# A change to a kernel

A Trainium2 kernel in Tile. Each change is traced through the code before it is run; then its result is given, and at the end why.

## The inputs

From the reference program:

~~~python
D_MODEL = 2048
BATCH = 1
SEQ = 256
DEPTH = 2
DEC_BATCH = 8
DEC_SEQ = 8
PAST_LEN = 2048
PAGE_SIZE = 128
GLA_HEADS = 4
GLA_KEY_DIM = D_MODEL // 2
GLA_VAL_DIM = D_MODEL
GLA_HEAD_K = GLA_KEY_DIM // GLA_HEADS
GLA_HEAD_V = GLA_VAL_DIM // GLA_HEADS
GLA_GATE_RANK = 16
GLA_GATE_TAU = 16.0
GLA_CHUNK = 64
GLA_IN_WIDTH = 2 * GLA_KEY_DIM + 2 * GLA_VAL_DIM + GLA_GATE_RANK
SG_WIDTH = D_MODEL
SG_GROUPS = 8
SG_GROUP_DIM = SG_WIDTH // SG_GROUPS
SG_CHUNK = 128
D_FF = 4 * D_MODEL
N_MIXERS = 2
N_GLA = (DEPTH + 1) // 2
N_SG = DEPTH // 2
DEEPNORM_ALPHA = (2.0 * DEPTH) ** 0.25
DEEPNORM_BETA = (8.0 * DEPTH) ** -0.25
LN_EPS = 1e-5
HEAD_NORM_EPS = 1e-6
kernel_name = "gla_gmlp_hybrid_deepnorm_step"
_drawn_inputs = setup_inputs
def setup_inputs(seed: int = 0) -> dict:
    key = jax.random.key(seed)
    ks = jax.random.split(key, 24)
    nrm = lambda k, shape, s: jax.random.normal(k, shape, jnp.float32) * s
    return {
        "x_prompt": nrm(ks[0], (BATCH, SEQ, D_MODEL), 1.0),
        "x_sample": nrm(ks[1], (DEC_BATCH, DEC_SEQ, D_MODEL), 1.0),
        "state_gla": nrm(ks[2], (N_GLA, DEC_BATCH, GLA_HEADS, GLA_HEAD_K, GLA_HEAD_V), 1.0),
        "gla_w_in": nrm(ks[3], (N_GLA, D_MODEL, GLA_IN_WIDTH), D_MODEL ** -0.5),
        "gla_w_gate": nrm(ks[4], (N_GLA, GLA_GATE_RANK, GLA_KEY_DIM), GLA_GATE_RANK ** -0.5),
        "gla_b_gate": nrm(ks[5], (N_GLA, GLA_KEY_DIM), 0.1),
        "gla_norm_g": 1.0 + nrm(ks[6], (N_GLA, GLA_HEADS, GLA_HEAD_V), 0.02),
        "gla_w_out": nrm(ks[7], (N_GLA, GLA_VAL_DIM, D_MODEL), GLA_VAL_DIM ** -0.5 * DEEPNORM_BETA),
        "sg_w_in": nrm(ks[8], (N_SG, D_MODEL, 2 * SG_WIDTH), D_MODEL ** -0.5),
        "sg_b_in": nrm(ks[9], (N_SG, 2 * SG_WIDTH), 0.02),
        "sg_v_norm_g": 1.0 + nrm(ks[10], (N_SG, SG_WIDTH), 0.02),
        "sg_v_norm_b": nrm(ks[11], (N_SG, SG_WIDTH), 0.02),
        "sg_w_spatial": nrm(ks[12], (N_SG, SG_GROUPS, SG_CHUNK, SG_CHUNK), SG_CHUNK ** -0.5),
        "sg_b_spatial": 1.0 + nrm(ks[13], (N_SG, SG_GROUPS, SG_CHUNK), 0.02),
        "sg_w_out": nrm(ks[14], (N_SG, SG_WIDTH, D_MODEL), SG_WIDTH ** -0.5 * DEEPNORM_BETA),
        "mlp_w1": nrm(ks[15], (DEPTH, D_MODEL, D_FF), D_MODEL ** -0.5),
        "mlp_w2": nrm(ks[16], (DEPTH, D_FF, D_MODEL), D_FF ** -0.5 * DEEPNORM_BETA),
        "ln1_g": 1.0 + nrm(ks[17], (DEPTH, D_MODEL), 0.02),
        "ln1_b": nrm(ks[18], (DEPTH, D_MODEL), 0.02),
        "ln2_g": 1.0 + nrm(ks[19], (DEPTH, D_MODEL), 0.02),
        "ln2_b": nrm(ks[20], (DEPTH, D_MODEL), 0.02),
    }
def setup_inputs(seed=0):
    import zlib
    import numpy as np
    out = dict(_drawn_inputs(seed))
    spreads = {}
    factors = {'gla_norm_g': 22.099, 'sg_v_norm_g': 8.079, 'sg_v_norm_b': 8.262, 'sg_b_spatial': 26.13}
    for name, (base, spread) in spreads.items():
        noise = np.random.default_rng([zlib.crc32(name.encode()), seed]).standard_normal(out[name].shape)
        drawn = base * np.exp(spread * noise) if base else spread * noise
        out[name] = __import__('jax').numpy.asarray(drawn.astype(out[name].dtype))
    for name, factor in factors.items():
        out[name] = (out[name] * factor).astype(out[name].dtype)
    return out
~~~

## The kernel

This version passes the check below.

~~~python
from contextlib import ExitStack
import concourse.bass as bass
import concourse.tile as tile
from concourse import mybir
from concourse._compat import with_exitstack
from concourse.masks import make_identity
F32 = mybir.dt.float32
F32R = mybir.dt.float32r
I32 = mybir.dt.int32
AF = mybir.ActivationFunctionType
ALU = mybir.AluOpType
AX = mybir.AxisListType
P = 128
D = 2048
KT = D // P
TP = 256
DB, DS = 8, 8
T = TP + DB * DS
TW = T + 2
H = 4
DK, DV = 256, 512
CH = 64
NCH = TP // CH
ALPHA = (2.0 * 2) ** 0.25
LN_EPS = 1e-5
HEAD_EPS = 1e-6
TAU = 16.0
UK = 4
UN = 256
NU = KT // UK
V_BG, V_NG = 0, 8
V_L1G, V_L1B, V_L2G, V_L2B = 24, 56, 88, 120
V_SB, V_SG, V_SBB = 152, 184, 200
V_N = 216
class Ring:
    def __init__(self, pool, tag):
        self.pool, self.tag = pool, tag
class Side:
    def __init__(self, steps, units):
        self.steps, self.units = list(steps), units
    def __call__(self):
        n = -(-len(self.steps) // max(self.units, 1))
        self.units -= 1
        for _ in range(n):
            self.steps.pop(0)()
    def flush(self):
        while self.steps:
            self.steps.pop(0)()
@with_exitstack
def step_kernel(ctx: ExitStack, tc: tile.TileContext, A):
    nc = tc.nc
    uid = [0]
    def nm(s):
        uid[0] += 1
        return f"{s}_{uid[0]}"
    cp = ctx.enter_context(tc.tile_pool(name="cp", bufs=1))
    big = ctx.enter_context(tc.tile_pool(name="big", bufs=1))
    wraw = ctx.enter_context(tc.tile_pool(name="wraw", bufs=3))
    wa = ctx.enter_context(tc.tile_pool(name="wa", bufs=4))
    mm = ctx.enter_context(tc.tile_pool(name="mm", bufs=4, space=bass.MemoryType.PSUM))
    gls = ExitStack()
    gl = gls.enter_context(tc.tile_pool(name="gl", bufs=4, space=bass.MemoryType.PSUM))
    mx = None
    rings = [Ring(wa, "a")]
    turn = [0]
    banks = [0]
    units = [0]
    def mmtile(n=T):
        if mx is not None:
            banks[0] = (banks[0] + 1) % 6
        return (mx if banks[0] > 3 else mm).tile([P, n], F32, tag="mm", name=nm("mm"), padded_shape=[P, 512])
    def gltile(n=512):
        return gl.tile([P, n], F32, tag="gl", name=nm("gl"), padded_shape=[P, 512])
    vec = cp.tile([P, V_N], F32, tag="vec", name="vec")
    nc.gpsimd.dma_start(vec[:], A["vec"])
    ident = cp.tile([P, P], F32, tag="ident", name="ident")
    make_identity(nc, ident[:])
    ones = cp.tile([P, P], F32, tag="ones", name="ones")
    nc.vector.memset(ones[:], 1.0)
    ones_r = cp.tile([P, P], F32R, tag="ones_r", name="ones_r")
    nc.vector.memset(ones_r[:].bitcast(F32), 1.0)
    eps_l = cp.tile([P, 1], F32, tag="epsl", name="eps_l")
    nc.vector.memset(eps_l[:], LN_EPS)
    eps_h = cp.tile([P, 1], F32, tag="epsh", name="eps_h")
    nc.vector.memset(eps_h[:], HEAD_EPS)
    def col(c):
        return vec[:, c : c + 1]
    def unit(w, row0, q, col0, ring):
        raw = wraw.tile([P, UK, UN], F32, tag="raw", name=nm("raw"))
        src = w[row0 // (UK * P) + q, col0 // UN]
        hi = ring.pool.tile([P, UK, UN], F32R, tag="h" + ring.tag, name=nm("wh"))
        lo = ring.pool.tile([P, UK, UN], F32R, tag="l" + ring.tag, name=nm("wl"))
        units[0] += 1
        step = 2 if units[0] <= 2 else UK
        for k in range(0, UK, step):
            ks = slice(k, k + step)
            nc.sync.dma_start(raw[:, ks, :], src[:, ks, :])
            nc.scalar.copy(hi[:, ks, :], raw[:, ks, :])
            nc.vector.tensor_sub(lo[:, ks, :], raw[:, ks, :], hi[:, ks, :].bitcast(F32))
        return hi, lo
    def next_ring():
        turn[0] += 1
        return rings[turn[0] % len(rings)]
    def mm3(ps, wh, wl, kk, n, rh, rl, k, c0, cn, first, last):
        s = slice(n * P, (n + 1) * P)
        x_h, x_l = rh[:, k, c0 : c0 + cn], rl[:, k, c0 : c0 + cn]
        nc.tensor.matmul(ps, wl[:, kk, s], x_h, start=first, stop=False)
        nc.tensor.matmul(ps, wh[:, kk, s], x_l, start=False, stop=False)
        nc.tensor.matmul(ps, wh[:, kk, s], x_h, start=False, stop=last)
    def group(w, row0, cols, rh, rl, evict, side=None, width=T, before=None):
        ps = [mmtile(width) for _ in range(2 * len(cols))]
        for q in range(NU):
            if before is not None:
                before(q)
            for i, c in enumerate(cols):
                wh, wl = unit(w, row0, q, c, next_ring())
                for n in range(2):
                    for kk in range(UK):
                        k = q * UK + kk
                        mm3(ps[2 * i + n][:], wh, wl, kk, n, rh, rl, k, 0, width, k == 0, k == KT - 1)
                if side is not None:
                    side()
        for n in range(2 * len(cols)):
            evict(n, ps[n])
    def rsqrt(out, src, scale, eps, eps_t, pool):
        w = pool.tile([P, T], F32, tag="nw", name=nm("nw"), bufs=1)
        y = pool.tile([P, T], F32, tag="ny", name=nm("ny"), bufs=1)
        nc.scalar.activation(y[:], src, AF.Abs_reciprocal_sqrt, bias=eps_t[:], scale=scale)
        nc.vector.tensor_scalar(w[:], src, -0.5 * scale, -0.5 * eps, op0=ALU.mult, op1=ALU.add)
        nc.vector.tensor_mul(w[:], w[:], y[:])
        nc.vector.tensor_mul(w[:], w[:], y[:])
        nc.vector.scalar_tensor_tensor(out, w[:], 1.5, y[:], op0=ALU.add, op1=ALU.mult)
    lp = l2 = z = None
    w_in = A["gla_w_in"]
    C_Q, C_K, C_V, C_R = 0, H * DK, 2 * H * DK, 2 * H * DK + H * DV
    def bigtile(tag, dt, name):
        return (lp if tag == "b1" else big).tile([P, KT, TW], dt, tag=tag, name=nm(name))
    def parts(pair, name):
        return bigtile(pair + "0", F32R, name + "h"), bigtile(pair + "1", F32R, name + "l")
    xh, xl = parts("a", "x")
    o_all = bigtile("b0", F32, "o_all")
    gst = ExitStack()
    gp = gst.enter_context(tc.tile_pool(name="gp", bufs=1))
    g2 = gst.enter_context(tc.tile_pool(name="g2", bufs=2))
    g3 = gst.enter_context(tc.tile_pool(name="g3", bufs=4))
    xT = A["xT"].rearrange("(k p) t -> p k t", p=P)
    def load_x(q):
        for k in range(4 * q, 4 * q + 4, 2):
            ks = slice(k, k + 2)
            raw = g3.tile([P, 2, DV], F32, tag="st", name=nm("xr"))
            xr = raw[:, :, 0:T]
            (nc.sync if q else nc.scalar).dma_start(xr, xT[:, ks, :])
            nc.scalar.copy(xh[:, ks, 0:T], xr)
            nc.vector.tensor_sub(xl[:, ks, 0:T], xr, xh[:, ks, 0:T].bitcast(F32))
    wgr = gp.tile([P, 2, TP], F32, tag="sq", name="wgr")[:, 0, :].rearrange("p (k n) -> p k n", n=16)
    nc.gpsimd.dma_start(wgr, A["gla_w_low"])
    wgr2 = g3.tile([P, 2, DV], F32, tag="st", name="wgr2")[:].rearrange("p a b -> p (a b)")
    for i in range(6):
        nc.gpsimd.dma_start(wgr2[16 * i : 16 * (i + 1), :], A["gla_w_gate"])
    wg2 = gp.tile([96, H * DK], F32R, tag="wg2", name="wg2")
    nc.scalar.copy(wg2[:], wgr2[0:96])
    nc.vector.tensor_sub(wg2[64:96, :], wgr2[64:96], wg2[64:96, :].bitcast(F32))
    smask = gp.tile([P, T], F32, tag="smask", name="smask")
    nc.vector.memset(smask[:], 1.0)
    nc.vector.memset(smask[:, 0:TP:CH], 0.0)
    nc.vector.memset(smask[:, TP:T:DS], 0.0)
    W0, W1 = TP, TP - P
    mf = gp.tile([P, DV], F32, tag="os", name="mf")[:, 0 : W0 + W1]
    nc.gpsimd.memset(mf, 1.0)
    for c0, w in ((0, W0), (W0, W1)):
        nc.gpsimd.affine_select(out=mf[:, c0 : c0 + w], in_=mf[:, c0 : c0 + w], compare_op=ALU.is_ge, fill=0.0,
                                base=0, pattern=[[1, w]], channel_multiplier=-1)
    mask_p = gp.tile([P, W0 + W1], I32, tag="maskp", name="mask_p")
    nc.vector.tensor_copy(mask_p[:], mf)
    ms2 = []
    for c in range(2):
        m = gp.tile([P, 4, DS], F32, tag=f"ms{c}", name=f"ms{c}")
        nc.gpsimd.memset(m[:], 1.0)
        nc.gpsimd.affine_select(out=m[:], in_=m[:], compare_op=ALU.is_ge, fill=0.0, base=-DS * c,
                                pattern=[[-32, 4], [0, DS]], channel_multiplier=1)
        nc.gpsimd.affine_select(out=m[:], in_=m[:], compare_op=ALU.is_ge, fill=0.0, base=DS * c,
                                pattern=[[32, 4], [1, DS]], channel_multiplier=-1)
        ms2.append(m)
    nc.vector.tensor_add(ms2[0][:], ms2[0][:], ms2[1][:])
    mask_s = gp.tile([P, 4, DS], I32, tag="masks", name="mask_s")
    nc.vector.tensor_copy(mask_s[:], ms2[0][:])
    scp = gp.tile([P, W0 + W1], F32, tag="scp", name="scp")
    nc.gpsimd.memset(scp[:], 0.0)
    scs = gp.tile([P, 2, 32], F32, tag="scs", name="scs")
    nc.gpsimd.memset(scs[:], 0.0)
    scst = gp.tile([P, 2, P], F32R, tag="scst", name="scst")
    nc.gpsimd.memset(scst[:].bitcast(F32), 0.0)
    QW = P + DS
    qm = gp.tile([P, 2, DB * QW], F32R, tag="qm", name="qm")
    nc.gpsimd.memset(qm[:].bitcast(F32), 0.0)
    fac = gp.tile([P, 2, 9], F32, tag="fac", name="fac")
    nc.vector.memset(fac[:], 1.0)
    glow = gp.tile([96, T], F32R, tag="glow", name="glow")
    def low_gate():
        wgp = []
        for i in range(2):
            t = g3.tile([P, 2, DV], F32R, tag="st", name=nm("wgp"))
            v = t[:].rearrange("p a (b c) -> p (a b) c", c=P)
            nc.vector.memset(t[:].bitcast(F32), 0.0)
            ks = slice(8 * i, 8 * i + 8)
            v3 = v[:, :, 0:96].rearrange("p k (c h n) -> p k c h n", c=3, h=2)
            w3 = wgr[:, ks, :].unsqueeze(2).to_broadcast([P, 8, 3, 16])
            nc.scalar.copy(v3[:, :, :, 0, :], w3)
            nc.vector.tensor_sub(v3[:, :, :, 1, :], w3, v3[:, :, :, 0, :].bitcast(F32))
            wgp.append(v)
        ps = gltile(T)
        for k in range(KT):
            lhs = wgp[k // 8][:, k % 8, :]
            nc.tensor.matmul(ps[:], lhs, xl[:, k, 0:T], start=(k == 0), stop=False)
            nc.tensor.matmul(ps[:], lhs, xh[:, k, 0:T], start=False, stop=(k == KT - 1))
        nc.scalar.copy(glow[:], ps[0:96, :])
        nc.vector.tensor_sub(glow[32:64, :], ps[32:64, :], glow[32:64, :].bitcast(F32))
    S0 = A["state"]
    SO = A["o_state_s"]
    def bc4(ap):
        return ap.rearrange("p (b o t) -> p b o t", b=DB, o=1)
    def chunks(ap):
        return ap.rearrange("p (n w) -> p n w", w=CH)
    class Head:
        def __init__(hd, h):
            hd.h = h
            hd.eb, hd.ei, hd.ee = {}, {}, {}
        def tiles(hd):
            hd.qd = gp.tile([P, 2, T], F32, tag="qd", name=nm("qd"))
            hd.qx = gp.tile([P, 2, 5 * CH], F32, tag="qx", name=nm("qx"))
            hd.kip = gp.tile([P, 2, TP], F32, tag="kip", name=nm("kip"))
            hd.kte = gp.tile([P, 2, T], F32, tag="kte", name=nm("kte"))
            hd.kis = gp.tile([P, 2, DB, 4, DS], F32, tag="kis", name=nm("kis"))
            hd.ktp = gp.tile([P, 2, DK], F32, tag="ktp", name=nm("ktp"))
            hd.kts = gp.tile([P, 2, DK], F32R, tag="kts", name=nm("kts"))
            hd.vtp = gp.tile([P, 2, DV], F32, tag="vtp", name=nm("vtp"))
            hd.vts = gp.tile([P, 2, DV], F32R, tag="vts", name=nm("vts"))
        def gate_logits(hd):
            hd.dec = g2.tile([P, 2, NCH + DB], F32, tag="dec", name=nm("dec"))
            for kt in range(2):
                hd.eb[kt] = g2.tile([P, T], F32, tag="eb", name=nm("eb"))
                hd.ei[kt] = g2.tile([P, T], F32, tag="ei", name=nm("ei"))
                f = 2 * hd.h + kt
                ps = gltile(T)
                nc.tensor.matmul(ps[:], wg2[:, f * P : (f + 1) * P], glow[:], start=True, stop=True)
                nc.scalar.activation(hd.eb[kt][:], ps[:], AF.Abs, bias=col(V_BG + f))
                nc.vector.tensor_scalar(hd.ei[kt][:], ps[:], col(V_BG + f), 0.0, op0=ALU.add, op1=ALU.min)
            for kt in range(2):
                nc.scalar.activation(hd.eb[kt][:], hd.eb[kt][:], AF.Exp, scale=-1.0)
        def gate_sums(hd):
            hd.b = {}
            for kt in range(2):
                g, mn = hd.eb[kt], hd.ei[kt]
                hd.b[kt] = b = g2.tile([P, T], F32, tag="b", name=nm("b"))
                hd.ee[kt] = ee = g2.tile([P, T], F32, tag="ee", name=nm("ee"))
                nc.scalar.activation(g[:], g[:], AF.Ln, bias=1.0)
                nc.vector.tensor_sub(mn[:], mn[:], g[:])
                nc.vector.tensor_tensor_scan(b[:], smask[:], mn[:], 0.0, op0=ALU.mult, op1=ALU.add)
                for c0, n, w in ((0, NCH, CH), (TP, DB, DS)):
                    v = b[:, c0 : c0 + n * w].rearrange("p (n w) -> p n w", w=w)
                    nc.vector.tensor_sub(
                        ee[:, c0 : c0 + n * w].rearrange("p (n w) -> p n w", w=w),
                        v[:, :, w - 1 : w].to_broadcast([P, n, w]),
                        v,
                    )
        def gate_decays(hd):
            for kt in range(2):
                eb, ei, ee, b = hd.eb[kt], hd.ei[kt], hd.ee[kt], hd.b[kt]
                nc.scalar.activation(eb[:], b[:], AF.Exp, scale=1.0 / TAU)
                nc.scalar.activation(ei[:], b[:], AF.Exp, scale=-1.0 / TAU)
                nc.scalar.activation(ee[:], ee[:], AF.Exp, scale=1.0 / TAU)
                nc.vector.tensor_copy(hd.dec[:, kt, 0:NCH], eb[:, CH - 1 : TP : CH])
                nc.vector.tensor_copy(hd.dec[:, kt, NCH:], eb[:, TP + DS - 1 : T : DS])
            hd.factors()
        def factors(hd):
            d1, d2, d3 = (hd.dec[:, :, c : c + 1] for c in (1, 2, 3))
            nc.vector.tensor_copy(fac[:, :, 1:2], d1)
            nc.vector.tensor_mul(fac[:, :, 2:3], d1, d2)
            nc.vector.tensor_copy(fac[:, :, 4:5], d2)
            nc.vector.tensor_copy(fac[:, :, 7:8], d3)
            nc.vector.tensor_mul(fac[:, :, 6:7], d2, d3)
            nc.vector.tensor_mul(fac[:, :, 5:6], fac[:, :, 2:3], d3)
        def ev_k(hd, kt, ps):
            ei, ee = hd.ei[kt], hd.ee[kt]
            kte = hd.kte[:, kt, :]
            nc.vector.tensor_mul(kte, ps[:], ee[:])
            nc.vector.tensor_mul(hd.kip[:, kt, :], ps[:, 0:TP], ei[:, 0:TP])
            nc.vector.tensor_mul(
                hd.kis[:, kt],
                bc4(ps[:, TP:T]).to_broadcast([P, DB, 4, DS]),
                bc4(ei[:, TP:T]).to_broadcast([P, DB, 4, DS]),
            )
            kend = gp.tile([P, TP], F32, tag="kend", name=nm("kend"))
            nc.vector.tensor_mul(chunks(kend[:]), chunks(kte[:, 0:TP]),
                                 fac[:, kt, 5:9].unsqueeze(2).to_broadcast([P, NCH, CH]))
            kst = g2.tile([P, DB, 4, DS], F32, tag="kst", name=nm("kst"))
            two = [P, DB, 2, DS]
            hi = kst[:, :, 0:2, :]
            nc.scalar.copy(hi.bitcast(F32R), bc4(kte[:, TP:T]).to_broadcast(two))
            nc.vector.tensor_sub(kst[:, :, 2:4, :], bc4(kte[:, TP:T]).to_broadcast(two), hi)
            pt = gltile()
            ks = kst[:].rearrange("p b c t -> p (b c t)")
            for blk in range(2):
                nc.tensor.transpose(pt[:, blk * P : (blk + 1) * P], kend[:, blk * P : (blk + 1) * P], ident[:])
            for g in range(2):
                nc.tensor.transpose(pt[:, TP + g * P : TP + (g + 1) * P], ks[:, g * P : (g + 1) * P], ident[:])
            cs = slice(kt * P, (kt + 1) * P)
            nc.scalar.copy(hd.ktp[:, :, cs], pt[:, 0:TP].rearrange("p (b f) -> p b f", f=P))
            nc.vector.tensor_copy(hd.kts[:, :, cs], pt[:, TP:].rearrange("p (b f) -> p b f", f=P))
        def ev_q(hd, kt, ps):
            qd = hd.qd[:, kt, :]
            nc.vector.scalar_tensor_tensor(qd, ps[:], DK ** -0.5, hd.eb[kt][:], op0=ALU.mult, op1=ALU.mult)
            qx = chunks(hd.qx[:, kt, :])
            for c0, n in ((0, 3), (3, 2)):
                nc.vector.tensor_mul(qx[:, c0 : c0 + n, :], chunks(qd[:, (NCH - n) * CH : TP]),
                                     fac[:, kt, c0 : c0 + n].unsqueeze(2).to_broadcast([P, n, CH]))
            qs = qd[:, TP:T].rearrange("p (b t) -> p b t", t=DS)
            qv = qm[:, kt, :].rearrange("p (b w) -> p b w", w=QW)
            nc.scalar.copy(qv[:, :, 0:DS], qs)
            nc.vector.tensor_sub(qv[:, :, DB * DS : DB * DS + DS], qs, qv[:, :, 0:DS].bitcast(F32))
        def ev_v(hd, vt, ps):
            vfm = g2.tile([P, TP], F32, tag="vfm", name=nm("vfm"))
            nc.scalar.copy(vfm[:], ps[:, 0:TP])
            vst = g2.tile([P, DB, 4, DS], F32, tag="vst", name=nm("vst"))
            two = [P, DB, 2, DS]
            hi = vst[:, :, 0::2, :]
            nc.scalar.copy(hi.bitcast(F32R), bc4(ps[:, TP:T]).to_broadcast(two))
            nc.vector.tensor_sub(vst[:, :, 1::2, :], bc4(ps[:, TP:T]).to_broadcast(two), hi)
            pt = gltile()
            vs = vst[:].rearrange("p b c t -> p (b c t)")
            for blk in range(2):
                nc.tensor.transpose(pt[:, blk * P : (blk + 1) * P], vfm[:, blk * P : (blk + 1) * P], ident[:])
            for g in range(2):
                nc.tensor.transpose(pt[:, TP + g * P : TP + (g + 1) * P], vs[:, g * P : (g + 1) * P], ident[:])
            cs = slice(vt * P, (vt + 1) * P)
            nc.scalar.copy(hd.vtp[:, :, cs], pt[:, 0:TP].rearrange("p (b f) -> p b f", f=P))
            nc.vector.tensor_copy(hd.vts[:, :, cs], pt[:, TP:].rearrange("p (b f) -> p b f", f=P))
        def project_kq(hd, side, before=None):
            h = hd.h
            def ev(n, ps):
                if n == 0:
                    side.flush()
                    hd.tiles()
                (hd.ev_k if n < 2 else hd.ev_q)(n % 2, ps)
            group(w_in, 0, (C_K + h * DK, C_Q + h * DK), xh, xl, ev, side, before=before)
        def project_v(hd):
            for v0 in (0, 2):
                group(w_in, 0, (C_V + hd.h * DV + v0 * P,), xh, xl, lambda n, ps, v0=v0: hd.ev_v(v0 + n, ps))
        def project_r(hd, side):
            hd.sr = []
            def ev(n, ps):
                sr = g2.tile([P, T], F32, tag="sr", name=nm("sr"), bufs=4)
                nc.scalar.activation(sr[:], ps[:], AF.Silu)
                hd.sr.append(sr)
            for v0 in (0, 2):
                group(w_in, 0, (C_R + hd.h * DV + v0 * P,), xh, xl, ev, side)
        def weigh(hd):
            for n in range(4):
                f = 4 * hd.h + n
                o = o_all[:, f, 0:T]
                nc.vector.scalar_tensor_tensor(o, o, col(V_NG + f), hd.sr[n][:], op0=ALU.mult, op1=ALU.mult)
        def finish(hd):
            for n in range(4):
                o = o_all[:, 4 * hd.h + n, 0:T]
                nc.vector.tensor_mul(o, o, hd.rs[:])
        def prompt_scores(hd):
            pc = gltile(W0 + W1)
            for kt in range(2):
                for c in range(NCH):
                    rows = slice((c % 2) * CH, (c % 2 + 1) * CH)
                    d0 = c * CH if c < 2 else W0 + (c - 2) * CH
                    nc.tensor.matmul(pc[rows, d0 : d0 + CH], hd.kip[:, kt, c * CH : (c + 1) * CH],
                                     hd.qd[:, kt, c * CH : (c + 1) * CH], start=(kt == 0 and c < 2),
                                     stop=(kt == 1 and c == NCH - 1))
                    if c < NCH - 1:
                        w = (NCH - 1 - c) * CH
                        rhs = hd.qd[:, kt, TP - CH : TP] if c == 2 else hd.qx[:, kt, 3 * CH * c : 3 * CH * c + w]
                        nc.tensor.matmul(pc[rows, d0 + CH : d0 + CH + w], hd.kte[:, kt, c * CH : (c + 1) * CH], rhs,
                                         start=False, stop=(kt == 1 and c == 2))
            for r0, a, b in ((0, 0, W0 + W1), (CH, CH, W0), (CH, W0 + CH, W0 + W1)):
                rows = slice(r0, r0 + CH)
                nc.vector.copy_predicated(scp[rows, a:b], mask_p[rows, a:b], pc[rows, a:b])
        def prompt_o(hd, i):
            h = hd.h
            if i == 0:
                hd.s1 = gp.tile([P, T], F32, tag="s1", name=nm("s1"))
            s1 = hd.s1
            po = gltile()
            pv = po[:].rearrange("p (v t) -> p v t", t=TP)
            for v in range(2):
                vs = slice((2 * i + v) * P, (2 * i + v + 1) * P)
                nc.tensor.matmul(pv[:, v, :], hd.vtp[:, 0, vs], scp[:, 0:W0], start=(v == 0), stop=False)
                nc.tensor.matmul(pv[:, v, P:TP], hd.vtp[:, 1, vs], scp[:, W0:], start=False, stop=(v == 1))
            nc.scalar.copy(o_all[:, 4 * h + 2 * i : 4 * h + 2 * i + 2, 0:TP], pv)
            sq = gp.tile([P, 2, TP], F32, tag="sq", name=nm("sq"))
            nc.scalar.activation(sq[:], pv, AF.Square)
            if i == 0:
                nc.vector.tensor_add(s1[:, 0:TP], sq[:, 0, :], sq[:, 1, :])
            else:
                for v in range(2):
                    nc.vector.tensor_add(s1[:, 0:TP], s1[:, 0:TP], sq[:, v, :])
        def prompt_state(hd, kt):
            if kt == 0:
                hd.S = g3.tile([P, 2, DV], F32, tag="st", name=nm("S"))
            pu = gltile()
            for blk in range(2):
                nc.tensor.matmul(pu[:], hd.ktp[:, blk, kt * P : (kt + 1) * P], hd.vtp[:, blk, :],
                                 start=(blk == 0), stop=(blk == 1))
            nc.scalar.copy(hd.S[:, kt, :], pu[:])
            if kt == 1:
                nc.gpsimd.dma_start(A["o_state_p"][hd.h].rearrange("(k p) v -> p k v", p=P), hd.S[:])
        def sample_scores(hd):
            for g in range(2):
                pc = gltile(32)
                for kt in range(2):
                    ki = hd.kis[:, kt].rearrange("p b c t -> p (b c t)")
                    nc.tensor.matmul(pc[:], ki[:, g * P : (g + 1) * P],
                                     hd.qd[:, kt, TP + 32 * g : TP + 32 * (g + 1)], start=(kt == 0), stop=(kt == 1))
                nc.vector.copy_predicated(scs[:, g, :], mask_s[:].rearrange("p a b -> p (a b)"), pc[:])
                hi = scst[:, g, 32 * g : 32 * (g + 1)]
                nc.scalar.copy(hi, scs[:, g, :])
                nc.vector.tensor_sub(scst[:, g, 64 + 32 * g : 64 + 32 * (g + 1)], scs[:, g, :], hi.bitcast(F32))
        def load(hd, b):
            hd.st[b] = g3.tile([P, 2, DV], F32, tag="st", name=nm("st"))
            nc.sync.dma_start(hd.st[b][:], S0[b, hd.h].rearrange("(k p) v -> p k v", p=P))
        def sample_first(hd):
            hd.st = {}
            hd.load(0)
            hd.load(1)
            hd.po = gltile()
            for g in range(2):
                nc.tensor.matmul(hd.po[:], scst[:, g, :], hd.vts[:, g, :], start=(g == 0), stop=False)
        def sample_step(hd, b, kt):
            g, i = b // 4, b % 4
            if kt == 0 and b + 2 < DB:
                hd.load(b + 2)
            st, po = hd.st[b], hd.po
            sth = g2.tile([P, DV], F32R, tag="sth", name=nm("sth"))
            stl = g2.tile([P, DV], F32R, tag="stl", name=nm("stl"))
            nc.scalar.copy(sth[:], st[:, kt, :])
            nc.vector.tensor_sub(stl[:], st[:, kt, :], sth[:].bitcast(F32))
            for part in (stl, sth):
                nc.tensor.matmul(po[:], qm[:, kt, b * P : (b + 1) * P], part[:], start=False,
                                 stop=(b == DB - 1 and kt == 1 and part is sth))
            pu = gltile()
            nc.tensor.matmul(pu[:], hd.kts[32 * i : 32 * (i + 1), g, kt * P : (kt + 1) * P],
                             hd.vts[32 * i : 32 * (i + 1), g, :], start=True, stop=True)
            nc.vector.scalar_tensor_tensor(st[:, kt, :], st[:, kt, :], hd.dec[:, kt, NCH + b : NCH + b + 1],
                                           pu[:], op0=ALU.mult, op1=ALU.add)
            if kt == 1:
                nc.gpsimd.dma_start(SO[b, hd.h].rearrange("(k p) v -> p k v", p=P), st[:])
        def sample_o(hd):
            h, s1 = hd.h, hd.s1
            os_ = gp.tile([P, DV], F32, tag="os", name=nm("os"))
            nc.scalar.copy(os_[:], hd.po[:])
            pt = gltile()
            for vt in range(4):
                nc.tensor.transpose(pt[:, vt * P : (vt + 1) * P], os_[:, vt * P : (vt + 1) * P], ident[:])
            pv = pt[:].rearrange("p (v c t) -> p v c t", v=4, c=2)
            o_s = o_all[:, 4 * h : 4 * h + 4, TP:T]
            nc.scalar.copy(o_s, pv[:, :, 0, :])
            nc.vector.tensor_add(o_s, o_s, pv[:, :, 1, :])
            sq = gp.tile([P, 4, DB * DS], F32, tag="sqs", name=nm("sq"))
            nc.scalar.activation(sq[:], o_s, AF.Square)
            nc.vector.tensor_reduce(s1[:, TP:T], sq[:].rearrange("p v t -> p t v"), axis=AX.X, op=ALU.add)
            pr = gltile(T)
            nc.tensor.matmul(pr[:], ones[:], s1[:], start=True, stop=True)
            hd.rs = gp.tile([P, T], F32, tag="rs", name=nm("rs"))
            rsqrt(hd.rs[:], pr[:], 1.0 / DV, HEAD_EPS, eps_h, gp)
        def steps(hd):
            yield hd.sample_scores
            yield hd.sample_first
            sample = [lambda b=b, kt=kt: hd.sample_step(b, kt) for b in range(DB) for kt in range(2)]
            prompt = [hd.prompt_scores, lambda: hd.prompt_o(0), lambda: hd.prompt_o(1),
                      lambda: hd.prompt_state(0), lambda: hd.prompt_state(1)]
            for i, p in enumerate(prompt):
                yield p
                yield from sample[2 * i : 2 * i + 2]
            yield from sample[2 * len(prompt) :]
            yield hd.sample_o
            yield hd.weigh
            yield hd.finish
    hds = [Head(h) for h in range(H)]
    for h, hd in enumerate(hds):
        gates = [hd.gate_logits, hd.gate_sums, hd.gate_decays]
        first = [lambda: None] * 2 + [lambda: load_x(2), lambda: load_x(3), low_gate] + gates
        hd.project_kq(Side(gates + side.steps if h else first, 2 * NU), None if h else lambda q: q > 1 or load_x(q))
        hd.project_v()
        side = Side(hd.steps(), 2 * NU + (2 * NU if h < H - 1 else 2))
        hd.project_r(side)
    oh, ol = parts("a", "o")
    def split_o(ks):
        for k in ks:
            nc.scalar.copy(oh[:, k, 0:T], o_all[:, k, 0:T])
            nc.vector.tensor_sub(ol[:, k, 0:T], o_all[:, k, 0:T], oh[:, k, 0:T].bitcast(F32))
    def second_half():
        nonlocal lp, l2, z, gl, mx
        side.flush()
        split_o(range(4 * (H - 1), 4 * H))
        gst.close()
        gls.close()
        gl = ctx.enter_context(tc.tile_pool(name="gs", bufs=2, space=bass.MemoryType.PSUM))
        mx = ctx.enter_context(tc.tile_pool(name="mx", bufs=2, space=bass.MemoryType.PSUM))
        banks[0] = 3
        lp = ctx.enter_context(tc.tile_pool(name="lp", bufs=1))
        l2 = ctx.enter_context(tc.tile_pool(name="l2", bufs=2))
        wb = ctx.enter_context(tc.tile_pool(name="wb", bufs=4))
        rings.append(Ring(wb, "b"))
        z = lp.tile([P, KT, T], F32, tag="z", name="z")
        for q in range(2):
            nc.gpsimd.dma_start(z[:, 8 * q : 8 * q + 8, :], xT[:, 8 * q : 8 * q + 8, :])
    class Norm:
        def __init__(self, src, vg, vb, raw=None, last=False):
            self.src, self.vg, self.vb, self.last = src, vg, vb, last
            self.A = lp.tile([P, T], F32, tag="stA", name=nm("stA"))
            self.Q = lp.tile([P, T], F32, tag="stQ", name=nm("stQ"))
            self.c = lp.tile([P, T], F32, tag="stc", name=nm("stc"))
            self.raw = None
            if raw is not None:
                self.raw = gh, gl_ = parts(raw, "dg")
            if raw is not None and not last:
                for j, v in enumerate((vg, vb)):
                    one = slice(T + j, T + j + 1)
                    full = vec[:, v : v + KT].unsqueeze(2)
                    nc.scalar.copy(gh[:, :, one], full)
                    nc.vector.tensor_sub(gl_[:, :, one], full, gh[:, :, one].bitcast(F32))
        def square(self, j):
            s = l2.tile([P, T], F32, tag="s", name=nm("s"))
            nc.scalar.activation(s[:], self.src[:, j, 0:T], AF.Square)
            return s
        def total(self, x):
            hi = l2.tile([P, T], F32R, tag="r", name=nm("hi"))
            lo = l2.tile([P, T], F32R, tag="f", name=nm("lo"))
            nc.scalar.copy(hi[:], x)
            nc.vector.tensor_sub(lo[:], x, hi[:].bitcast(F32))
            p = gltile(T)
            nc.tensor.matmul(p[:], ones_r[:], lo[:], start=True, stop=False)
            nc.tensor.matmul(p[:], ones_r[:], hi[:], start=False, stop=not self.last)
            return p
        def take(self, j):
            A_, Q_, d = self.A[:], self.Q[:], self.src[:, j, 0:T]
            s = self.square(j) if j else None
            if j == 0:
                nc.scalar.copy(A_, d)
                nc.scalar.activation(Q_, d, AF.Square)
            elif j < KT - 2 or not self.last:
                nc.vector.tensor_add(A_, A_, d)
                nc.vector.tensor_add(Q_, Q_, s[:])
            if j == KT - (3 if self.last else 1):
                self.pA, self.pQ = self.total(A_), self.total(Q_)
            if j >= KT - 2 and self.last:
                nc.tensor.matmul(self.pA[:], ones[:], d, start=False, stop=(j == KT - 1))
                nc.tensor.matmul(self.pQ[:], ones[:], s[:], start=False, stop=(j == KT - 1))
            if self.raw is not None:
                gh, gl_ = self.raw[0][:, j, 0:T], self.raw[1][:, j, 0:T]
                g = 1.0 if self.last else col(self.vg + j)
                nc.scalar.activation(gh, d, AF.Identity, scale=g)
                nc.vector.scalar_tensor_tensor(gl_, d, g, gh.bitcast(F32), op0=ALU.mult, op1=ALU.subtract)
        def add(self, j):
            h_ = KT // 2
            if j == 0:
                return
            if j == 1:
                nc.vector.tensor_add(self.A[:], self.src[:, 0, 0:T], self.src[:, 1, 0:T])
            elif j < h_ - 1:
                nc.vector.tensor_add(self.A[:], self.A[:], self.src[:, j, 0:T])
            elif j >= h_:
                self.take(j)
            else:
                a = l2.tile([P, T], F32R, tag="r", name=nm("a"))
                nc.vector.tensor_add(a[:], self.A[:], self.src[:, j, 0:T])
                p = gltile(T)
                nc.tensor.matmul(p[:], ones_r[:], a[:], start=True, stop=True)
                nc.scalar.activation(self.c[:], p[:], AF.Copy, scale=1.0 / (h_ * P))
                for i in range(h_):
                    nc.vector.tensor_sub(self.src[:, i, 0:T], self.src[:, i, 0:T], self.c[:])
                    self.take(i)
        def close(self):
            m2 = l2.tile([P, T], F32, tag="m2", name=nm("m2"), bufs=1)
            self.nd = lp.tile([P, T], F32, tag="nd", name=nm("nd"))
            self.rstd = lp.tile([P, T], F32, tag="rstd", name=nm("rstd"))
            nc.scalar.activation(m2[:], self.pA[:], AF.Square, scale=1.0 / D)
            nc.scalar.activation(self.nd[:], self.pA[:], AF.Copy, scale=-1.0 / D)
            nc.vector.scalar_tensor_tensor(m2[:], self.pQ[:], 1.0 / D, m2[:], op0=ALU.mult, op1=ALU.subtract)
            rsqrt(self.rstd[:], m2[:], 1.0, LN_EPS, eps_l, l2)
        def apply(self, j, yh=None, yl=None):
            y = self.src[:, j, 0:T]
            t = l2.tile([P, T], F32, tag="t", name=nm("t"), bufs=3)
            nc.vector.tensor_add(t[:], self.nd[:], y)
            nc.vector.scalar_tensor_tensor(t[:], t[:], col(self.vg + j), self.rstd[:], op0=ALU.mult, op1=ALU.mult)
            if yh is not None:
                nc.scalar.activation(yh[:, j, 0:T], t[:], AF.Identity, bias=col(self.vb + j))
            nc.scalar.activation(y, t[:], AF.Identity, bias=col(self.vb + j))
            if yh is not None:
                nc.vector.tensor_sub(yl[:, j, 0:T], y, yh[:, j, 0:T].bitcast(F32))
        def correct(self, ps):
            wgb = l2.tile([P, 2], F32, tag="wgb", name=nm("wgb"), bufs=4)
            nc.scalar.copy(wgb[:], ps[:, T:TW])
            t = l2.tile([P, T], F32, tag="t", name=nm("t"), bufs=3)
            nc.vector.scalar_tensor_tensor(t[:], self.nd[:], wgb[:, 0:1], ps[:, 0:T], op0=ALU.mult, op1=ALU.add)
            nc.vector.tensor_mul(t[:], t[:], self.rstd[:])
            return t, wgb[:, 1:2]
    def gemm(w, row0, col0, rh, rl, evict, quad=False, side=None, before=None):
        i = 0
        while i < D // UN:
            n2 = 2 if quad and i == 0 else 1
            group(w, row0, [col0 + (i + m) * UN for m in range(n2)], rh, rl,
                  lambda n, ps, i=i: evict(2 * i + n, ps), side, before=before if i == 0 else None)
            i += n2
    def gemm_of(norm, out, w, col0, evict_raw, evict):
        yh, yl = parts(out, "y")
        norm.close()
        side = Side([lambda j=j: norm.apply(j, yh, yl) for j in range(KT)], 3 * NU)
        group(w, 0, (col0, col0 + UN), *norm.raw, evict_raw, side, width=TW)
        side.flush()
        for i in range(2, D // UN):
            group(w, 0, (col0 + i * UN,), yh, yl, lambda n, ps, i=i: evict(2 * i + n, ps))
        return yh, yl
    def residual_gemm(w, rh, rl, row0, scale, vg, vb, raw, quad=False, side=None, before=None, last=False):
        norm = None
        def evict(j, ps):
            nonlocal norm
            if j == 0:
                norm = Norm(z, vg, vb, raw, last)
            zj = z[:, j, :]
            if j < KT // 2:
                nc.vector.scalar_tensor_tensor(zj, zj, scale, ps[:], op0=ALU.mult, op1=ALU.add)
            else:
                nc.vector.tensor_add(zj, zj, ps[:])
            norm.add(j)
            if j == KT // 2 - 1:
                for i in range(KT // 2, KT):
                    zi = z[:, i, :]
                    nc.vector.scalar_tensor_tensor(zi, zi, scale, norm.c[:], op0=ALU.mult, op1=ALU.subtract)
        gemm(w, row0, 0, rh, rl, evict, quad, side, before)
        return norm
    def mlp(i, norm, y_in, h_in, vg, vb, raw, last=False):
        w1, w2 = A["mlp_w1"][i], A["mlp_w2"][i]
        NC_ = 4
        for c in range(NC_):
            hs = []
            def sq_relu(j, x, r):
                if not hs:
                    hs.extend(parts(h_in, "h"))
                hh, hl = hs
                f = l2.tile([P, T], F32, tag="f", name=nm("f"))
                nc.vector.scalar_tensor_tensor(f[:], x, 0.0, r[:], op0=ALU.max, op1=ALU.mult)
                nc.scalar.copy(hh[:, j, 0:T], f[:])
                nc.vector.tensor_sub(hl[:, j, 0:T], f[:], hh[:, j, 0:T].bitcast(F32))
            def evict(j, ps):
                r = l2.tile([P, T], F32, tag="r", name=nm("r"))
                nc.scalar.activation(r[:], ps[:], AF.Relu)
                sq_relu(j, ps[:], r)
            def evict_raw(j, ps):
                t, wb_ = norm.correct(ps)
                r = l2.tile([P, T], F32, tag="r", name=nm("r"))
                nc.scalar.activation(r[:], t[:], AF.Relu, bias=wb_)
                sq_relu(j, r[:], r)
            if c == 0:
                yh, yl = gemm_of(norm, y_in, w1, 0, evict_raw, evict)
            else:
                gemm(w1, 0, c * D, yh, yl, evict)
            if c < NC_ - 1:
                def evz(j, ps, s=ALPHA if c == 0 else 1.0):
                    nc.vector.scalar_tensor_tensor(z[:, j, :], z[:, j, :], s, ps[:], op0=ALU.mult, op1=ALU.add)
                gemm(w2, c * D, 0, *hs, evz)
            else:
                return residual_gemm(w2, *hs, c * D, 1.0, vg, vb, raw, last=last)
    split_o(range(4 * (H - 1)))
    def before(q):
        if q == NU - 1:
            second_half()
    norm = residual_gemm(A["gla_w_out"], oh, ol, 0, ALPHA, V_L1G, V_L1B, "b", quad=True,
                         side=side, before=before)
    norm = mlp(0, norm, "a", "b", V_L2G, V_L2B, "a")
    nv = v = wsT = bb = wss = u_st = None
    def spatial():
        nonlocal wsT, bb, wss, u_st
        bsp = bigtile("a1", F32, "bsp")
        bs = bsp[:].rearrange("p k t -> p (k t)")
        wsT = bs[:, 0 : 8 * P].rearrange("p (g t) -> p g t", g=8)
        bb = bs[:, 8 * P : 16 * P].rearrange("p (g t) -> p g t", g=8)
        wss = bs[:, 16 * P : 20 * P].rearrange("p (g t) -> p g t", g=8)
        u_st = bs[:, 20 * P : 20 * P + 8 * T].rearrange("p (g t) -> p g t", g=8)
        nc.gpsimd.dma_start(wsT, A["sg_wT"])
        nc.gpsimd.affine_select(out=wsT, in_=wsT, compare_op=ALU.is_ge, fill=0.0, base=0,
                                pattern=[[0, 8], [1, P]], channel_multiplier=-1)
        nc.gpsimd.dma_start(bb, A["sg_bs"].partition_broadcast(P))
        nc.vector.memset(wss[0:64], 0.0)
        for b in range(DB):
            nc.gpsimd.dma_start(wss[DS * b : DS * (b + 1), :, DS * b : DS * (b + 1)], A["sg_wT"][0:DS, :, 0:DS])
        nc.gpsimd.affine_select(out=wss[0:64], in_=wss[0:64], compare_op=ALU.is_ge, fill=0.0, base=0,
                                pattern=[[0, 8], [1, 64]], channel_multiplier=-1)
    def put_v(j, x, bias):
        nonlocal v, nv
        if j == 0:
            v = bigtile("a0", F32, "v")
            nv = Norm(v, V_SG, V_SBB)
        vj = v[:, j, 0:T]
        nc.scalar.activation(vj, x, AF.Gelu, bias=bias)
        if j >= KT // 2:
            nc.vector.tensor_sub(vj, vj, nv.c[:])
        nv.add(j)
        if j == 3:
            spatial()
    def ev_v_raw(j, ps):
        t, wb_ = norm.correct(ps)
        bias = l2.tile([P, 1], F32, tag="bias", name=nm("bias"))
        nc.vector.tensor_add(bias[:], wb_, col(V_SB + KT + j))
        put_v(j, t[:], bias[:])
    yh, yl = gemm_of(norm, "b", A["sg_w_in"], D, ev_v_raw, lambda j, ps: put_v(j, ps[:], col(V_SB + KT + j)))
    nv.close()
    oV = A["o_vT"].rearrange("(k p) t -> p k t", p=P)
    def mix(j):
        g = j // 2
        pt = gltile(T + 64)
        for blk in range(2):
            nc.tensor.transpose(pt[:, blk * P : (blk + 1) * P], v[:, j, blk * P : (blk + 1) * P], ident[:])
        nc.tensor.transpose(pt[0:64, TP : TP + P], v[:, j, TP:T], ident[:])
        vt = l2.tile([P, 2, P], F32, tag="vt", name=nm("vt"))
        vs = l2.tile([64, P], F32, tag="vs", name=nm("vs"))
        nc.scalar.copy(vt[:], pt[:, 0:TP].rearrange("p (b f) -> p b f", f=P))
        nc.scalar.copy(vs[:], pt[0:64, TP : TP + P])
        pm = gltile(T)
        for blk in range(2):
            nc.tensor.matmul(pm[:, blk * P : (blk + 1) * P], vt[:, blk, :], wsT[:, g, :], start=True, stop=True)
        nc.tensor.matmul(pm[:, TP:T], vs[:], wss[0:64, g, :], start=True, stop=True)
        return pm, g
    def mixed(j, pm, g):
        for blk in range(2):
            nc.vector.tensor_add(v[:, j, blk * P : (blk + 1) * P], pm[:, blk * P : (blk + 1) * P], bb[:, g, :])
        nc.vector.tensor_add(
            v[:, j, TP:T].rearrange("p (b t) -> p b t", t=DS),
            pm[:, TP:T].rearrange("p (b t) -> p b t", t=DS),
            bb[:, g : g + 1, 0:DS].to_broadcast([P, DB, DS]),
        )
    def mix4(j0):
        for j in range(j0, j0 + 4):
            nv.apply(j)
        nc.gpsimd.dma_start(oV[:, j0 : j0 + 4, :], v[:, j0 : j0 + 4, TP:T])
    def ev_u(j, ps):
        u = u_st[:, j % 8, :]
        nc.scalar.activation(u, ps[:], AF.Gelu, bias=col(V_SB + j))
        nc.vector.tensor_mul(v[:, j, 0:T], v[:, j, 0:T], u)
    steps = []
    for j in range(KT):
        if j % 4 == 0:
            steps.append(lambda j=j: mix4(j))
        steps.append(lambda j=j: mixed(j, *mix(j)))
    side = Side(steps, 6 * NU)
    gemm(A["sg_w_in"], 0, 0, yh, yl, ev_u, side=side)
    ph, pl = parts("b", "p")
    for k in range(KT):
        nc.scalar.copy(ph[:, k, 0:T], v[:, k, 0:T])
        nc.vector.tensor_sub(pl[:, k, 0:T], v[:, k, 0:T], ph[:, k, 0:T].bitcast(F32))
    norm = residual_gemm(A["sg_w_out"], ph, pl, 0, ALPHA, V_L1G + KT, V_L1B + KT, "a", quad=True)
    norm = mlp(1, norm, "b", "a", V_L2G + KT, V_L2B + KT, "b", last=True)
    on_pool = (5, 9, 13)
    dh, dl = norm.raw
    ps = {}
    ident_r = l2.tile([P, P], F32R, tag="vs", name="ident_r")
    nc.scalar.copy(ident_r[:], ident[:])
    def put_d(j):
        ps[j] = mmtile()
        nc.tensor.matmul(ps[j][:], ident_r[:], dl[:, j, 0:T], start=True, stop=False)
        nc.tensor.matmul(ps[j][:], ident_r[:], dh[:, j, 0:T], start=False, stop=False)
    on_pe = [j for j in range(KT) if j not in on_pool]
    for j in on_pe[:6]:
        put_d(j)
    norm.close()
    nh = l2.tile([P, T], F32R, tag="r", name="nh")
    nl = l2.tile([P, T], F32R, tag="f", name="nl")
    nc.scalar.copy(nh[:], norm.nd[:])
    nc.vector.tensor_sub(nl[:], norm.nd[:], nh[:].bitcast(F32))
    oT = A["o_yT"].rearrange("(k p) t -> p k t", p=P)
    for j in range(KT):
        y, g, b = z[:, j, :], col(norm.vg + j), col(norm.vb + j)
        if j in on_pool:
            t = l2.tile([P, T], F32, tag="s", name=nm("t"))
            nc.gpsimd.tensor_add(t[:], norm.nd[:], y)
            nc.gpsimd.tensor_mul(t[:], t[:], norm.rstd[:])
            nc.gpsimd.tensor_scalar(y, t[:], g, b, op0=ALU.mult, op1=ALU.add)
        else:
            if j not in ps:
                put_d(j)
            t = l2.tile([P, T], F32, tag="t", name=nm("t"), bufs=3)
            nc.tensor.matmul(ps[j][:], ident_r[:], nl[:], start=False, stop=False)
            nc.tensor.matmul(ps[j][:], ident_r[:], nh[:], start=False, stop=True)
            nc.vector.scalar_tensor_tensor(t[:], ps[j][:], g, norm.rstd[:], op0=ALU.mult, op1=ALU.mult)
            nc.scalar.activation(y, t[:], AF.Identity, bias=b)
        if j < 2:
            nc.sync.dma_start(oT[:, j, :], z[:, j, :])
        elif j % 2 == 1:
            nc.sync.dma_start(oT[:, j - 1 : j + 1, :], z[:, j - 1 : j + 1, :])
def kernel(**inputs):
    import numpy as np
    import concourse.bacc as _bacc
    import concourse.tile as _tile
    from concourse.bass_utils import run_bass_kernel_spmd as _run
    I = {k: np.asarray(v) for k, v in inputs.items()}
    def cols(*vs):
        return np.concatenate([v.reshape(-1, P) for v in vs], axis=0)
    vec = cols(I["gla_b_gate"][0], I["gla_norm_g"][0], I["ln1_g"], I["ln1_b"], I["ln2_g"], I["ln2_b"],
               I["sg_b_in"][0], I["sg_v_norm_g"][0], I["sg_v_norm_b"][0])
    x = np.concatenate([I["x_prompt"].reshape(TP, D), I["x_sample"].reshape(DB * DS, D)], axis=0)
    def by_units(w):
        *n, r, c = w.shape
        w = w.reshape(*n, r // (UK * P), UK, P, c // UN, UN)
        i = len(n)
        return w.transpose(*range(i), i, i + 3, i + 2, i + 1, i + 4)
    w_in, n_in = I["gla_w_in"][0], I["gla_w_in"].shape[2] - I["gla_w_gate"].shape[1]
    arrays = {
        "vec": vec.T,
        "xT": x.T,
        "state": I["state_gla"][0],
        "gla_w_in": by_units(w_in[:, :n_in]),
        "gla_w_low": w_in[:, n_in:].reshape(KT, P, -1).transpose(1, 0, 2),
        "gla_w_gate": I["gla_w_gate"][0],
        "gla_w_out": by_units(I["gla_w_out"][0]),
        "sg_w_in": by_units(I["sg_w_in"][0]),
        "sg_wT": I["sg_w_spatial"][0].transpose(2, 0, 1),
        "sg_bs": I["sg_b_spatial"][0],
        "sg_w_out": by_units(I["sg_w_out"][0]),
        "mlp_w1": by_units(I["mlp_w1"]),
        "mlp_w2": by_units(I["mlp_w2"]),
    }
    arrays = {k: np.ascontiguousarray(a) for k, a in arrays.items()}
    outs = {
        "o_yT": (D, T),
        "o_state_p": (H, DK, DV),
        "o_state_s": (DB, H, DK, DV),
        "o_vT": (D, DB * DS),
    }
    nc = _bacc.Bacc("TRN2", target_bir_lowering=False, num_devices=1)
    A = {k: nc.dram_tensor(k, a.shape, F32, kind="ExternalInput").ap() for k, a in arrays.items()}
    A.update({k: nc.dram_tensor(k, s, F32, kind="ExternalOutput").ap() for k, s in outs.items()})
    with _tile.TileContext(nc, schedule_with_timeline_sim=True) as tc:
        step_kernel(tc, A)
    r = _run(nc, [arrays], core_ids=[0]).results[0]
    y = np.asarray(r["o_yT"]).T
    return (
        np.ascontiguousarray(y[:TP]).reshape(1, TP, D),
        np.ascontiguousarray(y[TP:]).reshape(DB, DS, D),
        np.asarray(r["o_state_p"]).reshape(1, 1, H, DK, DV),
        np.asarray(r["o_state_s"]).reshape(1, DB, H, DK, DV),
        np.ascontiguousarray(np.asarray(r["o_vT"]).T).reshape(1, DB, DS, D),
    )
~~~

## The check

Each version is built for the chip and then run in the instruction-level simulator with its race detector on. The run must end, and the outputs must be finite and agree with the reference within bounds. A version can fail by a data race, a semaphore race, a deadlock, NaN or inf, wrong values, a read of memory that it has not written, or a refusal by the build. The simulator fills memory that was never written with NaN and refuses most reads of bytes that still belong to an earlier tile. Tile gives a tile its slot at its first write; tiles of one tag take their slots in the order in which the code first writes them, while other ready work may be reordered; a deadlock over slots is found when the kernel is built.

## Change 1, to the kernel above

~~~diff
--- before.py
+++ after.py
@@ -153,10 +153,10 @@
             nc.scalar.copy(xh[:, ks, 0:T], xr)
             nc.vector.tensor_sub(xl[:, ks, 0:T], xr, xh[:, ks, 0:T].bitcast(F32))
     wgr = gp.tile([P, 2, TP], F32, tag="sq", name="wgr")[:, 0, :].rearrange("p (k n) -> p k n", n=16)
-    nc.gpsimd.dma_start(wgr, A["gla_w_low"])
-    wgr2 = g3.tile([P, 2, DV], F32, tag="st", name="wgr2")[:].rearrange("p a b -> p (a b)")
+    nc.scalar.dma_start(wgr, A["gla_w_low"])
+    wgr2 = gp.tile([P, 2, DV], F32, tag="vtp", name="wgr2")[:].rearrange("p a b -> p (a b)")
     for i in range(6):
-        nc.gpsimd.dma_start(wgr2[16 * i : 16 * (i + 1), :], A["gla_w_gate"])
+        nc.scalar.dma_start(wgr2[16 * i : 16 * (i + 1), :], A["gla_w_gate"])
     wg2 = gp.tile([96, H * DK], F32R, tag="wg2", name="wg2")
     nc.scalar.copy(wg2[:], wgr2[0:96])
     nc.vector.tensor_sub(wg2[64:96, :], wgr2[64:96], wg2[64:96, :].bitcast(F32))
@@ -483,7 +483,7 @@
     hds = [Head(h) for h in range(H)]
     for h, hd in enumerate(hds):
         gates = [hd.gate_logits, hd.gate_sums, hd.gate_decays]
-        first = [lambda: None] * 2 + [lambda: load_x(2), lambda: load_x(3), low_gate] + gates
+        first = [lambda: [load_x(q) for q in (2, 3)], low_gate, *gates]
         hd.project_kq(Side(gates + side.steps if h else first, 2 * NU), None if h else lambda q: q > 1 or load_x(q))
         hd.project_v()
         side = Side(hd.steps(), 2 * NU + (2 * NU if h < H - 1 else 2))
~~~

### Trace

1. The diff, in order.
 - `wgr` load: the queue goes from gpsimd to scalar. It touches tag "sq" in `gp` and DRAM `gla_w_low`.
 - `wgr2`: moves from `g3` tag "st" (4 slots) to `gp` tag "vtp" (1 slot), with shape [P, 2, DV] F32 unchanged.
 - Six `gla_w_gate` loads: gpsimd to scalar, 16 partitions each.
 - `first`: from eight entries to five. Both late `load_x` calls share one entry, and `low_gate` is the second entry. It touches `xh`, `xl`, "st" tiles, a "gl" PSUM tile and `glow`.

2. The scalar queue loads. Can this engine issue them? Source and destination are both F32, so nothing is cast. The Trainium skill's DMA page ties cast and accumulate to GpSimd and allows plain copies from SP or ACT. `load_x(0)` already uses `nc.scalar.dma_start`. Both consumers are traced after these loads, so Tile derives the waits. Closed.

3. `wgr2` under tag "vtp". Who else holds that slot? `hd.vtp = gp.tile([P, 2, DV], F32, tag="vtp", ...)` is created in `tiles`, called at `n == 0` of the first `ev`, and first written in `ev_v`. The last readers of `wgr2` are `nc.scalar.copy(wg2[:], wgr2[0:96])` and the `tensor_sub` on rows 64:96, both traced well before. The slot is released after them and no cycle forms. The size is 2*512*4 = 4096 bytes for both users, so `gp` does not grow. The loads fill rows 0..95 (6*16) and the reads stop at 96. Closed.

4. "st" slots. `load_x(0)` takes two, then `load_x(2)` and `load_x(3)` take four, each released after its copy and subtract. `low_gate` holds two at once, out of four. `wgr2` no longer takes one. Each wait is on earlier work only, so there is no deadlock here.

5. The `Side` arithmetic for head 0. `Side(first, 2 * NU)` has units = 8 and five steps.
 - Call 1: ceil(5/8) = 1, runs the double load.
 - Call 2: ceil(4/7) = 1, runs `low_gate`.
 - Call 3: ceil(3/6) = 1, `gate_logits`.
 - Call 4: ceil(2/5) = 1, `gate_sums`.
 - Call 5: ceil(1/4) = 1, `gate_decays`.
 - Calls 6 to 8: zero steps.

6. Where do those calls fall in `group`? There are two columns, so `side()` runs twice per q, and `before(q)` runs at the head of each q.
 - q=0: `before(0)` calls `load_x(0)`, writing k 0..3. After i=0, call 1 runs `load_x(2)` and `load_x(3)`, writing k 8..15. After i=1, call 2 runs `low_gate`.
 - q=1: only now does `before(1)` call `load_x(1)`, writing k 4..7.
 - In the old list, calls 1 and 2 did nothing, calls 3 and 4 (q=1) loaded k 8..15, and call 5 (q=2) ran `low_gate`, with all sixteen k written.

7. Does `low_gate` need k 4..7? Its loop is `for k in range(KT)`, with moving operands `xl[:, k, 0:T]` and `xh[:, k, 0:T]`. First trip k=0: written. k=4: no earlier writer of `xh[:, 4, 0:T]` or `xl[:, 4, 0:T]` exists. The same holds for k=5, 6 and 7. k=8 and k=15: written by call 1.

8. Could Tile order `load_x(1)` ahead of the read? Tile tracks dependences in traced order. The write of k 4..7 is traced after the read, so it becomes a write-after-read: the copy waits for the matmul. Reordering ready work cannot turn it round. No race arises, but the read precedes the data.

9. Could those bytes hold something valid? `xh` and `xl` are the first tiles of tags "a0" and "a1" in `big`, a pool opened at the start and never closed. Nothing fills them apart from `load_x`. The bytes are never-written SBUF, which the simulator holds as NaN. They would go through `ps` into `glow`, every gate and the states.

10. Remaining places. The projection at q=2 and q=3 finds k 8..15 loaded earlier, and q=1 follows `before(1)`, so the main matmuls are sound. `gate_logits` follows `low_gate`, so `glow` has a writer. `wgr` in "sq" has its last read in `low_gate`, before `prompt_o` reuses the tag.

11. Weighing. The one fault is certain on every schedule: the low-rank gate matmuls at k 4..7 read `xl` and `xh` before anything has written them. The NaN in the outputs would be its consequence, met later. The forecast is a read of never-written memory, with NaN as the nearest alternative label.

Verdict before the run: it reads memory that it has not written, or goes out of bounds (chance of passing: 2 in 100).

### Result

The version read memory that it had not written, or went out of bounds.

~~~text
RuntimeError: Attempt to read data for sbuf tensor xl_2_89 (id: 13) accessed memory that's uninitialized
~~~

## Trying a fix

Steps 6 and 7 found this: the message's `xl_2_89` is the `xl` tile that `low_gate` reads at k 4..7 before `before(1)` runs `load_x(1)`. A repair must move `low_gate` past that load; one idle step does so and keeps the merged loads.

~~~diff
--- before.py
+++ after.py
@@ -484,5 +484,5 @@
     for h, hd in enumerate(hds):
         gates = [hd.gate_logits, hd.gate_sums, hd.gate_decays]
-        first = [lambda: [load_x(q) for q in (2, 3)], low_gate, *gates]
+        first = [lambda: [load_x(q) for q in (2, 3)], lambda: None, low_gate, *gates]
         hd.project_kq(Side(gates + side.steps if h else first, 2 * NU), None if h else lambda q: q > 1 or load_x(q))
         hd.project_v()
~~~

Six steps over 8 units give one step in each of the first six calls. Call 3, in q=1, runs `low_gate` after `load_x` of 0, 2, 3 and 1, so all sixteen k are written. The gates end at call 6, before the first `ev_k`. The order of "st" tiles changes, but each wait is on earlier work. The moved `wgr2` and scalar-queue loads stay untried to the end, a small risk. Chance of passing: 94 in 100.

The patched version passed the check.

The run confirms that `low_gate` on call 3 finds all sixteen k written, and that nothing else in the change fails the check; the patched version was not run on a chip. The patch cures the fault. The try said that a repair must move `low_gate`; tracing `load_x(1)` before call 2 would also repair the order. The patch gives up one call of the earlier start, against call 5 before the change. The idle step could also stand before the double load, which would leave `low_gate` on call 3.

## Why change 1 failed

The rule comes from the check and the message: a plain matmul may not read bytes never written. Tile orders accesses as traced, so a later write can only follow the read. In the original kernel two empty steps and two separate load steps held `low_gate` back to call 5, in q=2, after `before(1)`. A chip would be harmed: stale SBUF bytes would enter `glow` and every gate (not run).

The trace in hindsight. Steps 6 and 7 decided it: they placed `low_gate` on call 2, in q=0, and found k 4..7 without a writer. Recounts hold: eight entries against five, one step on each of calls 1 to 5, 4096 bytes per partition for both users of "vtp", and rows 0..95. The patched version keeps the scalar-queue loads and `wgr2` on "vtp", so what steps 2 and 3 found holds in the simulator. The trace named no second fault, and the run showed none.

To carry over. When a list of interleaved side steps is shortened or padding steps are removed, place each step on its call and loop trip again, and check that every part of a tile that it reads was written earlier in traced order, including writes made by a separate hook such as `before(q)`.
